# A change to a kernel

A Trainium2 kernel in Tile for eight cores. Each change is traced through the code before it is run; then its result is given, and at the end why.

## The inputs

From the reference program:

~~~python
D_MODEL = 1024
BATCH = 1
SEQ = 512
DEPTH = 1
CHUNK = 64
CONV_CH = D_MODEL
CONV_K = 31
D_INNER = 2 * D_MODEL
HEAD_DIM = 64
N_HEADS = D_INNER // HEAD_DIM
N_GROUPS = 8
HEADS_PER_GROUP = N_HEADS // N_GROUPS
D_STATE = 128
SSM_CONV_K = 4
XBC_CH = D_INNER + 2 * N_GROUPS * D_STATE
FFN_HIDDEN = ((8 * D_MODEL // 3 + 255) // 256) * 256
RMS_EPS = 1e-6
LN_EPS = 1e-5
OFF_Z = 2 * CONV_CH
OFF_XBC = OFF_Z + D_INNER
OFF_DT = OFF_XBC + XBC_CH
OFF_GATE = OFF_DT + N_HEADS
IN_COLS = OFF_GATE + 2 * D_MODEL
kernel_name = "hybrid_conformer_ssd_block"
_drawn_inputs = setup_float32
def setup_float32(seed: int = 0) -> dict:
    key = jax.random.key(0)
    ks = jax.random.split(key, 24)
    f32 = jnp.float32
    def nrm(k, shape, scale):
        return jax.random.normal(k, shape, f32) * scale
    def gain(k, n):
        return 1.0 + 0.05 * jax.random.normal(k, (DEPTH, n), f32)
    u = jax.random.uniform(ks[13], (DEPTH, N_HEADS), f32)
    dt0 = jnp.exp(u * (math.log(0.1) - math.log(1e-3)) + math.log(1e-3))
    dt_bias = dt0 + jnp.log(-jnp.expm1(-dt0))
    a_log = jnp.log(jax.random.uniform(ks[14], (DEPTH, N_HEADS), f32, 1.0, 16.0))
    return {
        "x": nrm(ks[0], (BATCH, SEQ, D_MODEL), 1.0),
        "mix_pre_g": gain(ks[1], D_MODEL),
        "w_in": nrm(ks[2], (DEPTH, D_MODEL, IN_COLS), D_MODEL ** -0.5),
        "gate_b": nrm(ks[3], (DEPTH, 2 * D_MODEL), 0.02),
        "glu_b": nrm(ks[4], (DEPTH, 2 * CONV_CH), 0.02),
        "conv_dw_w": nrm(ks[5], (DEPTH, CONV_K, CONV_CH), CONV_K ** -0.5),
        "conv_dw_b": nrm(ks[6], (DEPTH, CONV_CH), 0.02),
        "conv_ln_g": gain(ks[7], CONV_CH),
        "conv_ln_b": nrm(ks[8], (DEPTH, CONV_CH), 0.02),
        "conv_pw_w": nrm(ks[9], (DEPTH, CONV_CH, D_MODEL), CONV_CH ** -0.5),
        "conv_pw_b": nrm(ks[10], (DEPTH, D_MODEL), 0.02),
        "ssm_conv_w": nrm(ks[11], (DEPTH, SSM_CONV_K, XBC_CH), SSM_CONV_K ** -0.5),
        "ssm_conv_b": nrm(ks[12], (DEPTH, XBC_CH), 0.02),
        "dt_bias": dt_bias,
        "a_log": a_log,
        "d_skip": 1.0 + 0.1 * jax.random.normal(ks[15], (DEPTH, N_HEADS), f32),
        "ssm_norm_g": gain(ks[16], D_INNER),
        "ssm_out_w": nrm(ks[17], (DEPTH, D_INNER, D_MODEL), D_INNER ** -0.5),
        "w_out": nrm(ks[18], (DEPTH, D_MODEL, D_MODEL), D_MODEL ** -0.5),
        "mix_post_g": gain(ks[19], D_MODEL),
        "ffn_pre_g": gain(ks[20], D_MODEL),
        "w_gate_up": nrm(ks[21], (DEPTH, D_MODEL, 2 * FFN_HIDDEN), D_MODEL ** -0.5),
        "w_down": nrm(ks[22], (DEPTH, FFN_HIDDEN, D_MODEL), FFN_HIDDEN ** -0.5),
        "ffn_post_g": gain(ks[23], D_MODEL),
    }
def setup_float32(seed=0):
    import zlib
    import numpy as np
    out = dict(_drawn_inputs(seed))
    spreads = {}
    factors = {'gate_b': 8.0,
     'glu_b': 5.604,
     'conv_dw_b': 3.211,
     'conv_ln_b': 6.83,
     'conv_pw_b': 4.181,
     'ssm_conv_b': 2.961}
    for name, (base, spread) in spreads.items():
        noise = np.random.default_rng([zlib.crc32(name.encode()), seed]).standard_normal(out[name].shape)
        drawn = base * np.exp(spread * noise) if base else spread * noise
        out[name] = jnp.asarray(drawn.astype(out[name].dtype))
    for name, factor in factors.items():
        out[name] = (out[name] * factor).astype(out[name].dtype)
    return out
def setup_inputs():
    return {k: jnp.asarray(v).astype(jnp.bfloat16) for k, v in setup_float32(0).items()}
~~~

## The kernel

This version passes the check below.

~~~python
import math
from concourse import mybir, bass
BF = mybir.dt.bfloat16
F32 = mybir.dt.float32
AF = mybir.ActivationFunctionType
ALU = mybir.AluOpType
CORES = ("core_a", "core_b", "hbm")
G = [list(range(8))]
D = 1024
HID = 352
OFF_Z, OFF_XBC, OFF_DT, OFF_GATE = 2048, 4096, 8192, 8224
def input_shard_spec():
    return {
        "x": (None, CORES, None),
        "conv_dw_w": (None, None, CORES),
        "conv_dw_b": (None, CORES),
        "dt_bias": (None, CORES),
        "a_log": (None, CORES),
        "d_skip": (None, CORES),
        "ssm_norm_g": (None, CORES),
        "w_down": (None, CORES, None),
    }
def kernel(tc, ins, outs):
    nc = tc.nc
    pe, dve, act, pool, sp = nc.tensor, nc.vector, nc.scalar, nc.gpsimd, nc.sync
    pid = sp.partition_id()
    out = outs[0]
    w_in = ins["w_in"][0]
    def kpn(ap):
        return ap.rearrange("(k p) n -> p k n", p=128)
    ET = mybir.EngineType
    SYNC = mybir.DependencyInfo(mybir.DependencyClass.Sync, mybir.DependencyReason.DATA)
    def after(load, trig):
        tc.add_manual_dep(load.ins, trig.ins.name, SYNC, reason="send first")
    with (
        tc.sbuf_pool(name="sb", bufs=1) as sb,
        tc.psum_pool(name="ps", bufs=1) as ps,
        tc.manual_schedule(engines={ET.PE, ET.Activation, ET.Pool, ET.SP, ET.DVE}),
    ):
        def acc(shape=(128, 512), dt=F32, name="acc"):
            return ps.tile(list(shape), dt, name=name, tag="acc", bufs=2)
        def cv(shape=(128, 512), dt=F32, name="cv"):
            return ps.tile(list(shape), dt, name=name, tag="cv", bufs=4)
        def ms(shape=(128, 512), dt=F32, name="ms"):
            return ps.tile(list(shape), dt, name=name, tag="ms", bufs=2)
        def T(shape, dt, name, tag=None):
            return sb.tile(list(shape), dt, name=name, tag=tag or name)
        act.preload_act_table_set("natural_log_exp_and_others")
        xs = T([64, D], BF, "xs")
        act.dma_start(out=xs[:], in_=ins["x"][0])
        vec = T([48, 128], BF, "vec")
        VEC = ["mix_pre_g", "conv_ln_g", "conv_ln_b", "mix_post_g", "ffn_pre_g", "ffn_post_g"]
        act.dma_start(out=vec[0:8, :], in_=ins["mix_pre_g"][0].rearrange("(k p) -> k p", p=128))
        wa = sb.tile([128, 8, 1024], BF, name="wa", tag="wa")
        wx = wa[:, :, 0:512]
        wz = wa[:, :, 512:768]
        wglu = wa[:, :, 768:1024].rearrange("p k (q c) -> p k q c", q=2)
        wdt = T([128, 8, 32], BF, "wdt")
        sp.dma_start(out=wz, in_=kpn(w_in[:, bass.ds(pid * 256 + OFF_Z, 256)]))
        ident = T([128, 128], BF, "ident")
        tri = T([128, 128], BF, "tri")
        trg = T([128, 128], BF, "trg")
        ones = T([128, 512], BF, "ones")
        omean = T([128, 128], BF, "omean")
        epsr = T([128, 1], F32, "epsr")
        epsl = T([128, 1], F32, "epsl")
        dve.memset(ones[:], 1.0)
        dve.memset(wdt[:], 0.0)
        sp.dma_start(out=wdt[:, :, 0:4], in_=kpn(w_in[:, bass.ds(pid * 4 + OFF_DT, 4)]))
        wn4 = T([4, 512], BF, "wn4")
        cw = ins["ssm_conv_w"][0]
        def two(v):
            return v.rearrange("(r n) -> r n", r=2)[:, bass.ds(pid * 128, 128)]
        sp.dma_start(out=wn4[:, 0:256], in_=cw[:, bass.ds(pid * 256, 256)])
        sp.dma_start(out=wn4[:, 256:512].rearrange("j (r n) -> j r n", r=2),
                     in_=cw[:, 2048:4096].rearrange("j (r n) -> j r n", r=2)[:, :, bass.ds(pid * 128, 128)])
        pv = T([10, 128], BF, "pv")
        cb = ins["ssm_conv_b"][0]
        sp.dma_start(out=pv[0:2, :], in_=cb[bass.ds(pid * 256, 256)].rearrange("(a p) -> a p", p=128))
        sp.dma_start(out=wx[:, :, 0:256], in_=kpn(w_in[:, bass.ds(pid * 256 + OFF_XBC, 256)]))
        pool.memset(epsr[:], 1e-6)
        pool.affine_select(out=ident[:], in_=ones[:, 0:128], pattern=[[-1, 128]], compare_op=ALU.is_equal,
                           fill=0.0, base=0, channel_multiplier=1)
        hrow = T([1, 3, 4], BF, "hrow")
        for i, n in enumerate(["a_log", "d_skip"]):
            pool.dma_start(out=hrow[:, 1 + i, :], in_=ins[n][:, :])
        dtb = T([128, 1], BF, "dtb")
        dve.memset(dtb[:], 0.0)
        pool.dma_start(out=dtb[0:4, :], in_=ins["dt_bias"].rearrange("a h -> h a"))
        pool.affine_select(out=tri[:], in_=ones[:, 0:128], pattern=[[1, 128]], compare_op=ALU.is_ge,
                           fill=0.0, base=0, channel_multiplier=-1)
        pool.affine_select(out=trg[:], in_=ones[:, 0:128], pattern=[[-1, 128]], compare_op=ALU.is_gt,
                           fill=0.0, base=0, channel_multiplier=1)
        dve.memset(omean[:], 1.0 / D)
        dve.memset(epsl[:], 1e-5)
        xb = T([128, 4, 515], BF, "xb")
        vp = T([128, 542], BF, "vp")
        dve.memset(xb[:, :, 0:3], 0.0)
        dve.memset(vp[:, 0:30], 0.0)
        d32 = T([128, 32], BF, "d32")
        for r in range(4):
            s = slice(32 * r, 32 * r + 32)
            dve.tensor_copy(d32[s, :], ident[s, s])
        sel = T([128, 4], F32, "sel")
        dve.tensor_copy(sel[:], d32[:, 0:4])
        dtbf = T([128, 1], F32, "dtbf")
        zrow = T([1, 128], BF, "zrow")
        dve.memset(zrow[:], 0.0)
        def warm(n):
            w = ms(name="warm")
            for _ in range(n):
                pe.matmul(w[:], lhsT=ones[:, 0:128], rhs=ones[:], start=True, stop=True)
        warm(7)
        junk = T([64, D], BF, "junk")
        ssq = T([64, 2], F32, "ssq")
        act.activation(junk[:, 0:512], xs[:, 0:512], AF.Square, accum_out=ssq[:, 0:1])
        dve.scalar_tensor_tensor(junk[:, 512:D], xs[:, 512:D], 1.0, xs[:, 512:D], ALU.mult, ALU.mult, accum_out=ssq[:, 1:2])
        ssb = T([64, 1], F32, "ssb")
        dve.tensor_scalar(ssb[:], ssq[:, 1:2], 1.0 / D, 1e-6, ALU.mult, ALU.add)
        lnx = T([64, 1], F32, "lnx")
        rsx = T([64, 1], F32, "rsx")
        act.activation(lnx[:], ssq[:, 0:1], AF.Ln, scale=1.0 / D, bias=ssb[:])
        act.activation(rsx[:], lnx[:], AF.Exp, scale=-0.5)
        dgx = T([64, 64], BF, "dgx")
        vecp = ms([128, 64], BF, "vecp")
        g0 = T([128, 8], F32, "g0")
        pe.transpose(vecp[:, 0:8], vec[0:8, :], ident[0:8, 0:8])
        dve.tensor_copy(g0[:], vecp[:, 0:8])
        dve.tensor_scalar(dgx[:], ident[0:64, 0:64], rsx[:], None, ALU.mult)
        hp = [ms([128, 4, 64], F32, "hp") for _ in range(2)]
        hm = [T([128, 4, 64], BF, f"hm{q}") for q in range(2)]
        hg = [sb.tile([128, 8, 4, 64], BF, name=f"hg{q}", tag=f"hg{q}") for q in range(2)]
        with tc.collective(replica_groups=G, shared_outs=[hg[0][:], hg[1][:]], sems=2) as c:
            for q in range(2):
                for k in range(4):
                    kk = 4 * q + k
                    pe.matmul(hp[q][:, k, :], lhsT=xs[:, 128 * kk:128 * kk + 128], rhs=dgx[:], start=True, stop=True)
                trig = dve.tensor_tensor(hm[q][:], hp[q][:],
                                  g0[:, 4 * q:4 * q + 4].unsqueeze(2).to_broadcast([128, 4, 64]), ALU.mult)
                inc = c.remote_dma_broadcast_einops(hg[q][:], hm[q][:], remote_sem=c.sems[q], repeat="R p k t -> S p R k t")
            for q in range(2):
                c.wait_inc(c.sems[q], inc, acquire=[hg[q][:]])
        warm(4)
        def h(k):
            return hg[k // 4][:, :, k % 4, :]
        ld = []
        for q in range(2):
            ld.append(sp.dma_start(out=wx[:, :, 256 + 128 * q:384 + 128 * q],
                                   in_=kpn(w_in[:, bass.ds(pid * 128 + OFF_XBC + 2048 + 1024 * q, 128)])))
        for l in ld:
            after(l, trig)
        sp.dma_start(out=pv[2:4, :], in_=two(cb[2048:4096]))
        sp.dma_start(out=pv[6:8, :], in_=two(ins["glu_b"][0]))
        sp.dma_start(out=pv[8:10, :], in_=two(ins["gate_b"][0]))
        pool.dma_start(out=pv[4:6, :], in_=ins["ssm_norm_g"][0].rearrange("(a p) -> a p", p=128))
        st31 = T([32, 128], BF, "st31")
        pool.dma_start(out=st31[0:31, :], in_=ins["conv_dw_w"][0])
        pool.dma_start(out=st31[31:32, :], in_=ins["conv_dw_b"][:, :])
        for i, n in enumerate(VEC):
            if i:
                pool.dma_start(out=vec[8 * i:8 * i + 8, :], in_=ins[n][0].rearrange("(k p) -> k p", p=128))
        pwb = T([128, D], BF, "pwb")
        pool.memset(pwb[:], 0.0)
        pool.dma_start(out=pwb[0:1, :], in_=ins["conv_pw_b"][:, :])
        for q in (1, 0):
            sp.dma_start(out=wglu[:, :, q, :], in_=kpn(w_in[:, bass.ds(pid * 128 + 1024 * q, 128)]))
        wg = T([128, 8, 2, 128], BF, "wg")
        for q in range(2):
            sp.dma_start(out=wg[:, :, q, :], in_=kpn(w_in[:, bass.ds(pid * 128 + OFF_GATE + 1024 * q, 128)]))
        wpw = sb.tile([128, 8, D], BF, name="wpw", tag="wpw")
        wso = sb.tile([128, 16, D], BF, name="wso", tag="wso")
        for q in range(2):
            sp.dma_start(out=wpw[:, 4 * q:4 * q + 4, :], in_=kpn(ins["conv_pw_w"][0, 512 * q:512 * q + 512, :]))
        for q in range(4):
            sp.dma_start(out=wso[:, 4 * q:4 * q + 4, :], in_=kpn(ins["ssm_out_w"][0, 512 * q:512 * q + 512, :]))
        hr_ps = ms([128, 512], F32, "hr_ps")
        dtp = hr_ps[:, 0:16].rearrange("p (c h) -> p c h", c=4)
        alp = hr_ps[:, 16:24].rearrange("p (c h) -> p c h", c=2)
        for i in range(2):
            pe.matmul(alp[:, i, :], lhsT=ones[0:1, 0:128], rhs=hrow[:, 1 + i, :], start=True, stop=True)
        dve.tensor_copy(dtbf[:], dtb[:])
        eal = T([128, 4], F32, "eal")
        act.activation(eal[:], alp[:, 0, :], AF.Exp)
        dsk = T([128, 4], F32, "dsk")
        dve.tensor_copy(dsk[:], alp[:, 1, :])
        dgd = [T([128, 128], BF, f"dgd{r}") for r in range(2)]
        for r in range(2):
            for q in range(2):
                s = slice(64 * q, 64 * q + 64)
                dve.tensor_scalar(dgd[r][s, :], ident[s, :], dsk[s, 2 * r + q:2 * r + q + 1], None, ALU.mult)
        zr = [T([128, 512], BF, f"zr{r}") for r in range(2)]
        za = [cv(name="za") for r in range(2)]
        for q in range(2):
            for r in range(2):
                for k in range(4 * q, 4 * q + 4):
                    pe.matmul(za[r][:], lhsT=wz[:, k, 128 * r:128 * r + 128], rhs=h(k), start=(k == 0), stop=(k == 7))
        dtps = cv(name="dtps")
        for k in range(8):
            o = 32 * (k % 4)
            pe.matmul(dtps[o:o + 32, :], lhsT=wdt[:, k, :], rhs=h(k), start=(k < 4), stop=(k >= 4), tile_position=(0, o))
        dtq = T([128, 512], F32, "dtq")
        act.activation(dtq[:], dtps[:], AF.Identity, bias=dtbf[:])
        for r in range(2):
            act.copy(zr[r][:], za[r][:])
        dta = T([128, 4, 4], F32, "dta")
        dt = T([128, 4, 4], F32, "dt")
        dA = T([128, 4, 4], BF, "dA")
        R = sb.tile([128, 4, 4, 128], BF, name="R", tag="R")
        dec = T([128, 2, 4, 4], F32, "dec")
        decp = hr_ps[:, 32:64].rearrange("p (a c h) -> p a c h", a=2, c=4)
        LEM = sb.tile([128, 3, 4, 4, 128], BF, name="LEM", tag="LEM")
        L, E, M = LEM[:, 0], LEM[:, 1], LEM[:, 2]
        def steps():
            for c in range(4):
                pe.matmul(dtp[:, c, :], lhsT=dtq[:, 128 * c:128 * c + 128], rhs=sel[:], start=True, stop=True)
            act.activation(dta[:], dtp, AF.Abs)
            act.activation(dta[:], dta[:], AF.Exp, scale=-1.0)
            act.activation(dta[:], dta[:], AF.Ln, bias=1.0)
            dve.scalar_tensor_tensor(dt[:], dtp, 0.0, dta[:], ALU.max, ALU.add)
            dve.scalar_tensor_tensor(dA[:], dt[:], -1.0, eal[:].unsqueeze(1).to_broadcast([128, 4, 4]), ALU.mult, ALU.mult)
            for hh in (0, 3, 1, 2):
                eng = pool if hh == 3 else dve
                eng.tensor_tensor(R[:, hh], tri[:].unsqueeze(1).to_broadcast([128, 4, 128]),
                                  dA[:, :, hh].unsqueeze(2).to_broadcast([128, 4, 128]), ALU.mult)
        def decays(hh):
            sg = cv([128, 512], F32, "sg")
            pe.matmul(sg[:], lhsT=trg[:], rhs=R[:, hh], start=True, stop=True)
            act.activation(L[:, hh], sg[:].rearrange("p (c l) -> p c l", c=4), AF.Exp)
            eg = cv([128, 512], F32, "eg")
            pe.matmul(eg[:], lhsT=ones[:, 0:128], rhs=R[:, hh], start=True, stop=True)
            act.activation(E[:, hh], eg[:].rearrange("p (c l) -> p c l", c=4), AF.Exp)
        wn4c = T([4, 4, 128], BF, "wn4c")
        dw4 = T([128, 16, 32], BF, "dw4")
        pc = T([128, 10], F32, "pc")
        gbh = T([128, 3], F32, "gbh")
        w31 = T([128, 32], F32, "w31")
        dw31 = T([128, 32, 32], BF, "dw31")
        vc = T([128, 6, 8], F32, "vc")
        gbc = T([128, 5, 8, 64], BF, "gbc")
        def params():
            dve.tensor_copy(wn4c[:].rearrange("j c (r i) -> j c r i", r=4),
                            wn4[:].rearrange("j (r c i) -> j c r i", r=4, c=4))
            st4p = cv([128, 128], BF, "st4p")
            for c in range(4):
                pe.transpose(st4p[:, 4 * c:4 * c + 4], wn4c[:, c, :], ident[0:4, 0:4])
            pe.transpose(st4p[:, 16:26], pv[:], ident[0:10, 0:10])
            pe.transpose(st4p[:, 32:64], st31[:], ident[0:32, 0:32])
            pe.transpose(st4p[:, 64:112], vec[:], ident[0:48, 0:48])
            w4 = T([128, 16], F32, "w4")
            dve.tensor_copy(w4[:], st4p[:, 0:16])
            dve.tensor_tensor(dw4[:], d32[:].unsqueeze(1).to_broadcast([128, 16, 32]),
                              w4[:].unsqueeze(2).to_broadcast([128, 16, 32]), ALU.mult)
            dve.tensor_copy(pc[:], st4p[:, 16:26])
            dve.tensor_scalar(gbh[:], pc[:, 7:10], 0.5, None, ALU.mult)
            dve.tensor_scalar(w31[:, 0:31], st4p[:, 32:63], 0.5, None, ALU.mult)
            dve.tensor_copy(w31[:, 31:32], st4p[:, 63:64])
            dve.tensor_copy(vc[:], st4p[:, 64:112].rearrange("p (a k) -> p a k", a=6))
            pool.tensor_tensor(dw31[:], d32[:].unsqueeze(1).to_broadcast([128, 32, 32]),
                               w31[:].unsqueeze(2).to_broadcast([128, 32, 32]), ALU.mult)
            for i in range(5):
                pool.tensor_copy(gbc[:, i], vc[:, 1 + i, :].unsqueeze(2).to_broadcast([128, 8, 64]))
        def proj(w, a=None, ks=range(8)):
            a = acc() if a is None else a
            for k in ks:
                pe.matmul(a[:], lhsT=w(k), rhs=h(k), start=(k == 0), stop=(k == 7))
            return a
        def xbc_proj(c):
            a = acc()
            for k in range(8):
                for r in range(4):
                    pe.matmul(a[32 * r:32 * r + 32, :], lhsT=wx[:, k, 128 * r + 32 * c:128 * r + 32 * c + 32], rhs=h(k),
                              start=(k == 0), stop=(k == 7), tile_position=(0, 32 * r))
            if c % 2:
                dve.tensor_copy(xb[:, c, 3:515], a[:])
            else:
                act.copy(xb[:, c, 3:515], a[:])
        xbc_proj(0)
        steps()
        xbc_proj(1)
        xbc_proj(2)
        pe.matmul(decp[:, 0], lhsT=trg[:], rhs=dA[:], start=True, stop=True)
        pe.matmul(decp[:, 1], lhsT=ones[:, 0:128], rhs=dA[:], start=True, stop=True)
        act.activation(dec[:], decp, AF.Exp)
        params()
        dj = T([128, 6, 4], F32, "dj")
        dve.tensor_copy(dj[:, 0:3], dec[:, 0, 0:3])
        dve.tensor_tensor(dj[:, 3:5], dj[:, 0:2], dec[:, 1, 1:3], ALU.mult)
        dve.tensor_tensor(dj[:, 5], dj[:, 3], dec[:, 1, 2], ALU.mult)
        decays(0)
        decays(1)
        xbc_proj(3)
        decays(2)
        decays(3)
        ag = proj(lambda k: wglu[:, k, 1, :])
        for hh in range(4):
            dve.tensor_tensor(L[:, hh], L[:, hh], tri[:].unsqueeze(1).to_broadcast([128, 4, 128]), ALU.mult)
        cps = [cv(name="c4") for _ in range(4)]
        for j in range(4):
            for c in range(4):
                for r in range(4):
                    pr = slice(32 * r, 32 * r + 32)
                    pe.matmul(cps[r][32 * c:32 * c + 32, :], lhsT=dw4[pr, 4 * c + j, :], rhs=xb[pr, c, j:j + 512],
                              start=(j == 0), stop=(j == 3), tile_position=(32 * r, 32 * c))
        act.preload_act_table_set("silu_and_others")
        tg = T([128, 512], BF, "tg")
        act.activation(tg[:], ag[:], AF.Tanh, scale=0.5, bias=gbh[:, 0:1])
        dve.tensor_scalar(tg[:], tg[:], 1.0, None, ALU.add)
        xbc = [T([128, 512], BF, f"xbc{r}") for r in range(4)]
        for r in (3, 0, 1, 2):
            act.activation(xbc[r][:], cps[r][:], AF.Silu, bias=pc[:, r:r + 1])
        xT, bT, cT = xbc[0:2], xbc[2], xbc[3]
        Cs = sb.tile([128, 4, 4, 128], BF, name="Cs", tag="Cs")
        cT3 = cT[:].rearrange("p (c l) -> p c l", c=4)
        for hh in range(4):
            (pool if hh > 1 else dve).tensor_tensor(Cs[:, hh], E[:, hh], cT3, ALU.mult)
        av = proj(lambda k: wglu[:, k, 0, :])
        xtp = acc([128, 4, 4, 64], BF, "xtp")
        for c in range(4):
            for r in range(2):
                pe.transpose(xtp[:, c, 2 * r:2 * r + 2, :], xT[r][:, 128 * c:128 * c + 128], ident[:])
        cbp = ms(name="cbp")
        for c in range(4):
            s = slice(128 * c, 128 * c + 128)
            pe.matmul(cbp[:, s], lhsT=bT[:, s], rhs=cT[:, s], start=True, stop=True)
        btp = ms([128, 3, 128], BF, "btp")
        for c in range(3):
            pe.transpose(btp[:, c, :], bT[:, 128 * c:128 * c + 128], ident[:])
        cbm = T([128, 4, 128], BF, "cbm")
        act.copy(cbm[:], cbp[:].rearrange("p (c l) -> p c l", c=4))
        btok = T([128, 3, 128], BF, "btok")
        act.copy(btok[:], btp[:])
        dve.scalar_tensor_tensor(vp[:, 30:542], av[:], pc[:, 6:7], tg[:], ALU.add, ALU.mult)
        vS = T([128, 8, 64], BF, "vS")
        gS = T([128, 8, 2, 64], BF, "gS")
        yS = T([128, 8, 2, 64], BF, "yS")
        vR = T([128, 8, 64], BF, "vR")
        gR = T([128, 8, 2, 64], BF, "gR")
        yR = T([128, 8, 2, 64], BF, "yR")
        xdt = T([128, 4, 4, 64], BF, "xdt")
        xde = T([128, 6, 4, 64], BF, "xde")
        dve.tensor_tensor(xdt[:].rearrange("p c h q -> p (c h) q"), xtp[:].rearrange("p c h q -> p (c h) q"),
                          dt[:].rearrange("p c h -> p (c h)").unsqueeze(2).to_broadcast([128, 16, 64]), ALU.mult)
        def decayed(eng, j, n):
            eng.tensor_tensor(xde[:, j:j + n].rearrange("p c h q -> p (c h) q"), xdt[:, 0:n].rearrange("p c h q -> p (c h) q"),
                              dj[:, j:j + n].rearrange("p c h -> p (c h)").unsqueeze(2).to_broadcast([128, 4 * n, 64]), ALU.mult)
        decayed(pool, 3, 2)
        decayed(dve, 0, 3)
        decayed(dve, 5, 1)
        for hh in (0, 1, 2):
            dve.tensor_tensor(M[:, hh], L[:, hh], cbm[:], ALU.mult)
        pool.tensor_tensor(M[:, 3], L[:, 3], cbm[:], ALU.mult)
        sz = T([128, 2, 512], BF, "sz")
        for r in range(2):
            act.activation(sz[:, r], zr[r][:], AF.Silu)
        act.preload_act_table_set("natural_log_exp_and_others")
        vps = [cv(name="c31") for _ in range(4)]
        def taps(m):
            for c in range(4):
                j = 4 * m + c
                for r in range(4):
                    pr = slice(32 * r, 32 * r + 32)
                    rhs = ones[pr, :] if j == 31 else vp[pr, j:j + 512]
                    pe.matmul(vps[r][32 * c:32 * c + 32, :], lhsT=dw31[pr, j, :], rhs=rhs,
                              start=(m == 0), stop=(m == 7), tile_position=(32 * r, 32 * c))
        for m in range(8):
            taps(m)
        S = T([128, 3, 4, 64], BF, "S")
        Tp = [ms([128, 2, 4, 64], F32, "Tp") for _ in range(2)]
        for j, cs in enumerate((((0, 0),), ((0, 3), (1, 1)), ((0, 5), (1, 4), (2, 2)))):
            for n, (c, sl) in enumerate(cs):
                pe.matmul(Tp[j // 2][:, j % 2], lhsT=btok[:, c, :], rhs=xde[:, sl], start=(n == 0), stop=(n == j))
        vpart = T([128, 4, 512], BF, "vpart")
        act.copy(vpart[:, 0, :], vps[0][:])
        act.copy(S[:, 0:2], Tp[0][:])
        act.copy(S[:, 2], Tp[1][:, 0])
        for r in range(1, 4):
            if r < 2:
                act.copy(vpart[:, r, :], vps[r][:])
            else:
                dve.tensor_copy(vpart[:, r, :], vps[r][:])
        yg = [T([128, 2, 256], BF, f"yg{r}") for r in range(2)]
        yn = [T([128, 2, 256], BF, f"yn{r}") for r in range(2)]
        ysq = [T([128, 2, 256], BF, f"ysq{r}") for r in range(2)]
        wo = sb.tile([128, 8, D], BF, name="wo", tag="wa")
        wgu = sb.tile([128, 8, 2, HID], BF, name="wgu", tag="LEM")
        wd = T([128, 3, D], BF, "wd")
        wgup = ins["w_gate_up"][0]
        def bc64(t):
            return t.unsqueeze(1).to_broadcast([128, 8, 64])
        with tc.collective(replica_groups=G, shared_outs=[vR[:], gR[:], yR[:]], sems=3) as col:
            Y = [acc([128, 2, 256], F32, "Y") for _ in range(2)]
            for f in range(2):
                y = Y[f]
                for r in range(2):
                    pe.matmul(y[:, r, :], lhsT=dgd[r][:], rhs=xT[r][:, 256 * f:256 * f + 256], start=(r == 0), stop=True,
                              skip_group_check=True)
                for r in range(2):
                    for c in (2 * f, 2 * f + 1):
                        s = slice(128 * (c % 2), 128 * (c % 2) + 128)
                        for q in range(2):
                            pe.matmul(y[64 * q:64 * q + 64, r, s], lhsT=xdt[:, c, 2 * r + q, :], rhs=M[:, 2 * r + q, c, :],
                                      start=False, stop=True, tile_position=(0, 64 * q), skip_group_check=True)
            for f in range(2):
                y = Y[f]
                for r in range(2):
                    for c in (2 * f, 2 * f + 1):
                        s = slice(128 * (c % 2), 128 * (c % 2) + 128)
                        for q in range(2):
                            if c:
                                pe.matmul(y[64 * q:64 * q + 64, r, s], lhsT=S[:, c - 1, 2 * r + q, :], rhs=Cs[:, 2 * r + q, c, :],
                                          start=False, stop=True, tile_position=(0, 64 * q), skip_group_check=True)
                dve.tensor_tensor(yg[f][:], y[:], sz[:, :, 256 * f:256 * f + 256], ALU.mult)
                dve.tensor_tensor(ysq[f][:], yg[f][:], yg[f][:], ALU.mult)
            vsum = cv(name="vsum")
            for r in range(4):
                pe.matmul(vsum[32 * r:32 * r + 32, :], lhsT=d32[:], rhs=vpart[:, r, :], start=True, stop=True,
                          tile_position=(0, 32 * r))
            act.copy(vS[:], vsum[:].rearrange("p (s t) -> p s t", s=8))
            iv = col.remote_dma_broadcast_einops(vR[:], vS[:], remote_sem=col.sems[0], rearrange="R p S f -> S p R f")
            for f in range(2):
                for r in range(2):
                    dve.tensor_scalar(yn[f][:, r], yg[f][:, r], pc[:, 4 + r:5 + r], None, ALU.mult)
            yms = [cv([128, 256], F32, "yms") for _ in range(2)]
            yln = [T([128, 256], F32, f"yln{f}") for f in range(2)]
            yrs = [T([128, 256], BF, f"yrs{f}") for f in range(2)]
            def yrstd(f):
                for r in range(2):
                    pe.matmul(yms[f][:], lhsT=ones[:, 0:128], rhs=ysq[f][:, r], start=(r == 0), stop=(r == 1))
                act.activation(yln[f][:], yms[f][:], AF.Ln, scale=1.0 / 256, bias=epsr[:])
                act.activation(yrs[f][:], yln[f][:], AF.Exp, scale=-0.5)
            def ysend(f):
                return dve.tensor_tensor(yS[:, 4 * f:4 * f + 4].rearrange("p s r t -> p r s t"),
                                         yn[f][:].rearrange("p r (s t) -> p r s t", s=4),
                                         yrs[f][:].rearrange("p (s t) -> p s t", s=4).unsqueeze(1).to_broadcast([128, 2, 4, 64]), ALU.mult)
            yrstd(0)
            ysend(0)
            gc = proj(lambda k: wg[:, k, 0, :], acc(), range(4))
            yrstd(1)
            col.wait_inc(col.sems[0], iv, acquire=[vR[:]])
            mu = ms([128, 64], F32, "mu")
            for k in range(8):
                pe.matmul(mu[:], lhsT=omean[:], rhs=vR[:, k, :], start=(k == 0), stop=(k == 7))
            xc = T([128, 8, 64], BF, "xc")
            dve.tensor_tensor(xc[:], vR[:], bc64(mu[:]), ALU.subtract)
            ysent = ysend(1)
            iy = col.remote_dma_broadcast_einops(yR[:], yS[:], remote_sem=col.sems[1], rearrange="R p S q f -> S p R q f")
            after(sp.dma_start(out=wo[:, 0:4, :], in_=kpn(ins["w_out"][0, 0:512, :])), ysent)
            xq = T([128, 8, 64], BF, "xq")
            act.activation(xq[:], xc[:], AF.Square)
            proj(lambda k: wg[:, k, 0, :], gc, range(4, 8))
            gs = proj(lambda k: wg[:, k, 1, :], acc(), range(4))
            va = ms([128, 64], F32, "va")
            for k in range(8):
                pe.matmul(va[:], lhsT=omean[:], rhs=xq[:, k, :], start=(k == 0), stop=(k == 7))
            proj(lambda k: wg[:, k, 1, :], gs, range(4, 8))
            vl = T([128, 64], F32, "vl")
            vr = T([128, 64], BF, "vr")
            act.activation(vl[:], va[:], AF.Ln, bias=epsl[:])
            act.activation(vr[:], vl[:], AF.Exp, scale=-0.5)
            act.preload_act_table_set("silu_and_others")
            u1 = T([128, 8, 64], BF, "u1")
            dve.tensor_tensor(u1[:], xc[:], gbc[:, 0], ALU.mult)
            dve.tensor_tensor(u1[:], u1[:], bc64(vr[:]), ALU.mult)
            dve.tensor_tensor(u1[:], u1[:], gbc[:, 1], ALU.add)
            vs = T([128, 8, 64], BF, "vs")
            for q, g in enumerate((gc, gs)):
                gsent = act.activation(gS[:, :, q, :], g[:].rearrange("p (s t) -> p s t", s=8), AF.Tanh, scale=0.5, bias=gbh[:, 1 + q:2 + q])
            act.activation(vs[:], u1[:], AF.Silu)
            col.wait_inc(col.sems[1], iy, acquire=[yR[:]])
            ig = col.remote_dma_broadcast_einops(gR[:], gS[:], remote_sem=col.sems[2], rearrange="R p S q f -> S p R q f")
            after(sp.dma_start(out=wo[:, 4:8, :], in_=kpn(ins["w_out"][0, 512:1024, :])), gsent)
            for q in range(2):
                after(sp.dma_start(out=wgu[:, :, q, :], in_=kpn(wgup[:, bass.ds(pid * HID + 2816 * q, HID)])), gsent)
            sp.dma_start(out=wd[:, 0:2, :], in_=kpn(ins["w_down"][0, 0:256, :]))
            sp.dma_start(out=wd[0:96, 2, :], in_=ins["w_down"][0, 256:352, :])
            act.preload_act_table_set("natural_log_exp_and_others")
            xTp = ms([128, 8, 64], BF, "xTp")
            for k in range(8):
                pe.transpose(xTp[:, k, :], xs[:, 128 * k:128 * k + 128], ident[0:64, 0:64])
            xTs = T([128, 8, 64], BF, "xTs")
            act.copy(xTs[:], xTp[:])
            wop = [cv([128, 4, 64], F32, "wop") for _ in range(2)]
            for t in wop:
                pe.matmul(t[:].rearrange("p a b -> p (a b)"), lhsT=zrow[:], rhs=ones[0:1, 0:256], start=True, stop=True)
            mx = T([128, 8, 64], BF, "mx")
            def halves(q):
                sl = slice(4 * q, 4 * q + 4)
                return sl, [(m, slice(128 * m, 128 * m + 128)) for m in range(4 * q, 4 * q + 4)]
            so = []
            for q in range(2):
                so.append(cv([128, 4, 64], F32, "so"))
                for m, s in halves(q)[1]:
                    for k in range(16):
                        pe.matmul(so[q][:, m % 4, :], lhsT=wso[:, k, s], rhs=yR[:, k // 2, k % 2, :], start=(k == 0), stop=(k == 15))
            xsq = T([128, 8, 64], BF, "xsq", "junk")
            act.activation(xsq[:], xTs[:], AF.Square)
            sxx = ms([128, 64], F32, "sxx")
            for k in range(8):
                pe.matmul(sxx[:], lhsT=omean[:], rhs=xsq[:, k], start=(k == 0), stop=(k == 7))
            sxe = T([128, 64], F32, "sxe")
            dve.tensor_scalar(sxe[:], sxx[:], 1e-6, None, ALU.add)
            xg = T([128, 8, 64], BF, "xg", "ysq1")
            pool.tensor_tensor(xg[:], xTs[:], gbc[:, 3], ALU.mult)
            col.wait_inc(col.sems[2], ig, acquire=[gR[:]])
        for q in range(2):
            sl = halves(q)[0]
            dve.scalar_tensor_tensor(mx[:, sl], gR[:, sl, 1, :], 1.0, so[q][:], ALU.add, ALU.mult)
        mc = T([128, 8, 64], BF, "mc")
        for q in range(2):
            sl, ml = halves(q)
            po = acc([128, 4, 64], F32, "po")
            for m, s in ml:
                for k in range(8):
                    pe.matmul(po[:, m % 4, :], lhsT=wpw[:, k, s], rhs=vs[:, k, :], start=(k == 0), stop=False)
                pe.matmul(po[:, m % 4, :], lhsT=pwb[:, s], rhs=ones[:, 0:64], start=False, stop=True)
            dve.scalar_tensor_tensor(mc[:, sl], gR[:, sl, 0, :], 1.0, po[:], ALU.add, ALU.mult)
            dve.tensor_tensor(mx[:, sl], mx[:, sl], mc[:, sl], ALU.add)
        for kh in range(2):
            for m in range(8):
                s = slice(128 * m, 128 * m + 128)
                for k in range(4 * kh, 4 * kh + 4):
                    pe.matmul(wop[m // 4][:, m % 4, :], lhsT=wo[:, k, s], rhs=mx[:, k, :], start=False, stop=(k == 7),
                              skip_group_check=True)
        def rstd(src, n, name):
            sm = ms([128, n], F32, name + "s")
            qs = []
            for j, (p, scale2) in enumerate(src):
                q = T([128, p.shape[1], n], BF, f"{name}q{j}")
                act.activation(q[:], p, AF.Square, scale=scale2)
                qs += [q[:, k, :] for k in range(p.shape[1])]
            for k in range(8):
                pe.matmul(sm[:], lhsT=omean[:], rhs=qs[k], start=(k == 0), stop=(k == 7))
            l = T([128, n], F32, name + "l")
            r = T([128, n], BF, name + "r")
            act.activation(l[:], sm[:], AF.Ln, bias=epsr[:])
            act.activation(r[:], l[:], AF.Exp, scale=-0.5)
            return r
        q1 = [T([128, 4, 64], BF, f"q1{q}") for q in range(2)]
        wv = T([128, 8, 64], BF, "wv", "yg0")
        w2 = T([128, 8, 64], BF, "w2", "yg1")
        xw = T([128, 8, 64], BF, "xw", "yn0")
        wvg = T([128, 8, 64], BF, "wvg", "yn1")
        for q in range(2):
            sl = halves(q)[0]
            act.activation(q1[q][:], wop[q][:], AF.Square, scale=0.5)
            dve.scalar_tensor_tensor(wv[:, sl], wop[q][:], 0.5, gbc[:, 2, sl], ALU.mult, ALU.mult)
            pool.tensor_tensor(wvg[:, sl], wv[:, sl], gbc[:, 3, sl], ALU.mult)
            dve.tensor_tensor(xw[:, sl], wv[:, sl], xTs[:, sl], ALU.mult)
        act.activation(w2[:, 0:4], wv[:, 0:4], AF.Square)
        dve.tensor_tensor(w2[:, 4:8], wv[:, 4:8], wv[:, 4:8], ALU.mult)
        s1 = ms([128, 64], F32, "s1")
        s23 = acc([128, 2, 64], F32, "s23")
        for k in range(8):
            pe.matmul(s1[:], lhsT=omean[:], rhs=q1[k // 4][:, k % 4], start=(k == 0), stop=(k == 7))
        l1 = T([128, 64], F32, "l1")
        r1 = T([128, 64], BF, "r1")
        act.activation(l1[:], s1[:], AF.Ln, bias=epsr[:])
        act.activation(r1[:], l1[:], AF.Exp, scale=-0.5)
        for i, t in enumerate((xw, w2)):
            for k in range(8):
                pe.matmul(s23[:, i], lhsT=omean[:], rhs=t[:, k], start=(k == 0), stop=(k == 7))
        sv = T([128, 64], F32, "sv")
        x1 = T([128, 8, 64], BF, "x1")
        x1g = T([128, 8, 64], BF, "x1g", "ysq0")
        dve.tensor_tensor(x1g[:, 0:4], wvg[:, 0:4], r1[:].unsqueeze(1).to_broadcast([128, 4, 64]), ALU.mult)
        dve.tensor_tensor(sv[:], s23[:, 1], r1[:], ALU.mult)
        dve.tensor_tensor(x1g[:, 4:8], wvg[:, 4:8], r1[:].unsqueeze(1).to_broadcast([128, 4, 64]), ALU.mult)
        dve.scalar_tensor_tensor(sv[:], s23[:, 0], 2.0, sv[:], ALU.mult, ALU.add)
        dve.tensor_tensor(x1g[:, 0:4], x1g[:, 0:4], xg[:, 0:4], ALU.add)
        dve.tensor_tensor(sv[:], sv[:], r1[:], ALU.mult)
        dve.tensor_tensor(x1g[:, 4:8], x1g[:, 4:8], xg[:, 4:8], ALU.add)
        dve.tensor_tensor(sv[:], sv[:], sxe[:], ALU.add)
        l2 = T([128, 64], F32, "l2")
        r2 = T([128, 64], BF, "r2")
        act.activation(l2[:], sv[:], AF.Ln)
        act.activation(r2[:], l2[:], AF.Exp, scale=-0.5)
        warm(11)
        act.preload_act_table_set("silu_and_others")
        h2 = [T([128, n, 32], BF, f"h2{q}") for q, n in enumerate((4, 4, 8))]
        h2a = sb.tile([128, 2, 8, 4, 32], BF, name="h2a", tag="hg0")
        h2g = [h2a[:, 0], h2a[:, 1]]
        h2g.append(sb.tile([128, 8, 8, 32], BF, name="h2g2", tag="hg1"))
        fS2 = [sb.tile([128, 2, 8, 4, 32], BF, name=f"fS{n}", tag=n) for n in ("Cs", "R")]
        fS = [fS2[q // 2][:, q % 2] for q in range(4)]
        fR = [T([128, 8, 4, 32], BF, f"fR{q}") for q in range(4)]
        oS = [T([32, D], BF, f"oS{q}") for q in range(2)]
        oR = [sb.tile([32, 8, D], BF, name=f"oR{q}", tag="wso" if q else "wpw") for q in range(2)]
        fa = [T([128, 3, 256], BF, f"fa{q}") for q in range(2)]
        W = (128, 128, 96)
        with tc.collective(replica_groups=G, shared_outs=[h2a[:], h2g[2][:]] + [t[:] for t in fR + oR], sems=9) as col:
            def hid(q, ch):
                for i in ch:
                    w = W[i]
                    pg = acc([128, 2, 256], F32, "gu")
                    for u in range(2):
                        for k in range(8):
                            pe.matmul(pg[0:w, u, :], lhsT=wgu[:, k, u, 128 * i:128 * i + w], rhs=h2g[2][:, :, k, :] if q else h2g[k // 4][:, :, k % 4, :],
                                      start=(k == 0), stop=(k == 7))
                    fs = sb.tile([128, 256], BF, name="fs", bufs=2)
                    act.activation(fs[0:w, :], pg[0:w, 0, :], AF.Silu)
                    dve.tensor_tensor(fa[q][0:w, i, :], fs[0:w, :], pg[0:w, 1, :], ALU.mult)
            def down(q, p):
                t = 2 * q + p
                for b in range(2):
                    a = cv([128, 2, 256], F32, "dn")
                    for mm in range(2):
                        m = 4 * p + 2 * b + mm
                        for i, w in enumerate(W):
                            pe.matmul(a[:, mm, :], lhsT=wd[0:w, i, 128 * m:128 * m + 128], rhs=fa[q][0:w, i, :], start=(i == 0), stop=(i == 2))
                    o = fS[t][:, :, 2 * b:2 * b + 2, :]
                    a3 = a[:].rearrange("p m (s t) -> p s m t", s=8)
                    if b:
                        act.copy(o, a3)
                    else:
                        dve.tensor_copy(o, a3)
                return col.remote_dma_broadcast_einops(fR[t][:], fS[t][:], remote_sem=col.sems[2 + t], rearrange="R p S q f -> S p R q f")
            fp = [None, None]
            def collect(q, p, inc):
                t = 2 * q + p
                col.wait_inc(col.sems[2 + t], inc, acquire=[fR[t][:]])
                if not p:
                    fp[q] = ms([128, 8, 32], F32, "fp")
                for r in range(8):
                    pe.matmul(fp[q][:, 4 * p:4 * p + 4, :], lhsT=ident[:], rhs=fR[t][:, r], start=(r == 0), stop=(r == 7))
            def norm(q):
                tl = slice(32 * q, 32 * q + 32)
                t3 = T([128, 8, 32], BF, f"t3{q}")
                r3 = rstd([(fp[q][:], 1.0)], 32, f"r3{q}")
                dve.tensor_tensor(t3[:], fp[q][:], gbc[:, 4, :, tl], ALU.mult)
                dve.tensor_tensor(t3[:], t3[:], r3[:].unsqueeze(1).to_broadcast([128, 8, 32]), ALU.mult)
                dve.tensor_tensor(t3[:], t3[:], x1[:, :, tl], ALU.add)
                return t3
            def send(q, t3):
                for b in range(2):
                    op = acc([32, 512], BF, "op")
                    for k in range(4):
                        pe.transpose(op[:, 128 * k:128 * k + 128], t3[:, 4 * b + k, :], ident[:])
                    if b:
                        act.copy(oS[q][:, 512:1024], op[:])
                    else:
                        dve.tensor_copy(oS[q][:, 0:512], op[:])
                return col.remote_dma_broadcast_einops(oR[q][:], oS[q][:], remote_sem=col.sems[6 + q], repeat="R p f -> S p R f")
            ih = []
            for i, (q, ks) in enumerate(((0, slice(0, 4)), (0, slice(4, 8)), (1, slice(0, 8)))):
                tl = slice(32 * q, 32 * q + 32)
                n = ks.stop - ks.start
                dve.tensor_tensor(h2[i][:], x1g[:, ks, tl], r2[:, tl].unsqueeze(1).to_broadcast([128, n, 32]), ALU.mult)
                ih.append(col.remote_dma_broadcast_einops(h2g[i][:], h2[i][:], remote_sem=col.sems[(0, 1, 8)[i]], repeat="R p k t -> S p R k t"))
            dve.tensor_tensor(x1[:], wv[:], bc64(r1[:]), ALU.mult)
            dve.tensor_tensor(x1[:], x1[:], xTs[:], ALU.add)
            col.wait_inc(col.sems[0], ih[0], acquire=[h2g[0][:]])
            col.wait_inc(col.sems[1], ih[1], acquire=[h2g[1][:]])
            hid(0, (0, 1, 2))
            col.wait_inc(col.sems[8], ih[2], acquire=[h2g[2][:]])
            hid(1, (0,))
            i0 = down(0, 0)
            i0 = down(0, 1)
            hid(1, (1, 2))
            act.preload_act_table_set("natural_log_exp_and_others")
            collect(0, 0, i0)
            collect(0, 1, i0)
            i1 = down(1, 0)
            t3 = norm(0)
            i1 = down(1, 1)
            io = send(0, t3)
            collect(1, 0, i1)
            collect(1, 1, i1)
            t3 = norm(1)
            io = send(1, t3)
            o4 = out[0].rearrange("(r q t) d -> q t r d", r=8, q=2)
            for q in range(2):
                col.wait_inc(col.sems[6 + q], io, acquire=[oR[q][:]])
                sp.dma_start(out=o4[q], in_=oR[q][:])
~~~

## The check

Each version is built for the chip and then run in the instruction-level simulator with its race detector on. The run must end, and the outputs must be finite and agree with the reference within bounds. A version can fail by a data race, a semaphore race, a deadlock, NaN or inf, wrong values, a read of memory that it has not written, or a refusal by the build. The simulator fills memory that was never written with NaN and refuses most reads of bytes that still belong to an earlier tile. Tile gives a tile its slot at its first write; tiles of one tag take their slots in the order in which the code first writes them, while other ready work may be reordered; a deadlock over slots is found when the kernel is built. The race detector takes semaphore waits and drains, with what follows from them, as order. Queue order serves between TensorE's matmuls and transposes, except in the row-tile case below; on another engine it does not order a compute instruction's write after an earlier compute instruction's read, whatever the distance. It also counts as data races, when nothing orders them, two engines on one PSUM bank and 32-partition quadrant, reads included; two matmuls from different row tiles of one tiling mode into one bank and quadrant; and two Pool instructions in which different Q7 cores both read or both write the same 16 partitions, the cores being counted from each operand's start partition. A wait on an engine's compute instruction covers its earlier compute instructions. Most reads of SBUF or PSUM bytes last written under another tensor's name are refused, padding included.

## Change 1, to the kernel above

~~~diff
--- before.py
+++ after.py
@@ -1,5 +1,6 @@
 import math
 from concourse import mybir, bass
+from concourse.libnrt import PhysicalAddress, get_dma_mask_from_physical, logical_to_physical_core_id
 BF = mybir.dt.bfloat16
 F32 = mybir.dt.float32
 AF = mybir.ActivationFunctionType
@@ -8,6 +9,13 @@
 G = [list(range(8))]
 D = 1024
 HID = 352
+def route_to_first(arm):
+    rank = arm.logical % 8
+    base = arm.logical - rank
+    dst = logical_to_physical_core_id(base, arm.node_id_4)
+    masks = [get_dma_mask_from_physical(logical_to_physical_core_id(base + r, arm.node_id_4), dst) for r in range(8)]
+    pa = PhysicalAddress.from_phys(dst, node_id=arm.node_id_4)
+    return rank, pa.pnc, pa.rid, masks[rank], sum(bin(m).count("1") for m in masks)
 OFF_Z, OFF_XBC, OFF_DT, OFF_GATE = 2048, 4096, 8192, 8224
 def input_shard_spec():
     return {
@@ -615,6 +623,7 @@
                         dve.tensor_copy(o, a3)
                 return col.remote_dma_broadcast_einops(fR[t][:], fS[t][:], remote_sem=col.sems[2 + t], rearrange="R p S q f -> S p R q f")
             fp = [None, None]
+            o4 = out[0].rearrange("(r q t) d -> q t r d", r=8, q=2)
             def collect(q, p, inc):
                 t = 2 * q + p
                 col.wait_inc(col.sems[2 + t], inc, acquire=[fR[t][:]])
@@ -639,7 +648,13 @@
                         act.copy(oS[q][:, 512:1024], op[:])
                     else:
                         dve.tensor_copy(oS[q][:, 0:512], op[:])
-                return col.remote_dma_broadcast_einops(oR[q][:], oS[q][:], remote_sem=col.sems[6 + q], repeat="R p f -> S p R f")
+                for arm in tc.SwitchCoreId([ET.Pool, ET.SP], n=128):
+                    rank, pnc, rid, mask, inc = route_to_first(arm)
+                    col.remote_dma(oR[q][:, rank, :], oS[q][:], remote_sem=col.sems[6 + q], pid=pnc, routing_id=rid,
+                                   dma_engine_mask=mask)
+                    if rank == 0:
+                        col.wait_inc(col.sems[6 + q], inc, acquire=[oR[q][:]])
+                        sp.dma_start(out=o4[q], in_=oR[q][:])
             ih = []
             for i, (q, ks) in enumerate(((0, slice(0, 4)), (0, slice(4, 8)), (1, slice(0, 8)))):
                 tl = slice(32 * q, 32 * q + 32)
@@ -662,12 +677,8 @@
             i1 = down(1, 0)
             t3 = norm(0)
             i1 = down(1, 1)
-            io = send(0, t3)
+            send(0, t3)
             collect(1, 0, i1)
             collect(1, 1, i1)
             t3 = norm(1)
-            io = send(1, t3)
-            o4 = out[0].rearrange("(r q t) d -> q t r d", r=8, q=2)
-            for q in range(2):
-                col.wait_inc(col.sems[6 + q], io, acquire=[oR[q][:]])
-                sp.dma_start(out=o4[q], in_=oR[q][:])
+            send(1, t3)
~~~

### Trace

1. The hunks, in order.
 - The import adds `PhysicalAddress`, `get_dma_mask_from_physical` and `logical_to_physical_core_id`.
 - `route_to_first(arm)` returns the rank, the target's physical core and routing id, this rank's DMA mask and the summed mask bits. No memory is touched.
 - `o4` moves up within the collective. Its expression is unchanged.
 - In `send`, one broadcast becomes a `SwitchCoreId` on Pool and SP with 128 arms. Each arm has one `col.remote_dma` into `oR[q][:, rank, :]` on `col.sems[6 + q]`. Rank 0 arms also have a wait and the store to `o4[q]`.
 - The tail drops both `wait_inc` calls and both stores, and `io` disappears.
 No pool tag, tile shape or PSUM allocation changes.

2. The rank arithmetic. For `arm.logical` 0, `rank` is 0 and `base` is 0. For 5, `rank` is 5 and `base` is 0. For 127, `rank` is 7 and `base` is 120. `dst` is always the physical form of `base`, so all eight members of a block of eight choose the same target. `G = [list(range(8))]` is one group of eight, and the list comprehension runs over its eight ranks. Whether the run numbers its cores from a multiple of 8 is not printed. If it starts at 0, rank equals the group index.

3. Slot agreement. The old line was `repeat="R p f -> S p R f"`, which put sender R's [32, 1024] block at `oR[q][:, R, :]` on each receiver S. The new destination is `oR[q][:, rank, :]`, also [32, 1024], from `oS[q][:]` of shape [32, 1024]. Ranks 0, 3 and 7 fill elements 0..1023, 3072..4095 and 7168..8191 of each partition's 8192. The eight blocks cover the tile once and do not overlap. Core 0 sends to itself as well, so block 0 is written. The rearrangement `(r q t) d -> q t r d` gives [32, 8, 1024] for each q, matching `oR[q]`, and token order is unchanged.

4. The count. Does the wait cover all eight arrivals? `inc` is `sum(bin(m).count("1") for m in masks)`, one increment per engine selected by each sender, over eight senders. If a mask had 16 bits, the total would be 128; with 2 bits each it would be 16. The Trainium skill's DMA page says that each participating engine's last descriptor is an ordered +1 to the semaphore, landing after that engine's data. It also says that a normal SWDGE transfer posts from all 16 engines. How a masked remote DMA posts is not printed. The sum agrees with one increment per selected engine. A wait for the complete sum cannot pass before all data lands, so no subset of senders can satisfy it under that reading.

5. Semaphore sharing. `sems=9` gives indices 0 to 8. Indices 0, 1 and 8 serve h2; 2 to 5 serve fR; 6 and 7 serve oR. `send(0)` uses 6 and `send(1)` uses 7, each once per executed arm. Only one arm runs on a core, so the 128 textual uses are one increment set and, on core 0, one wait. On cores 1 to 7 semaphores 6 and 7 receive nothing and are waited on by nothing. That closes a mixing of halves.

6. The early wait as a possible deadlock. Core 0 now waits on `sems[6]` inside `send(0)`, before `collect(1, 0, i1)`. Can any peer's first send need something that core 0 issues after that wait? The order is `i1 = down(1, 0)`, `t3 = norm(0)`, `i1 = down(1, 1)`, `send(0, t3)`. Peer 5's `send(0)` needs `fp[0]`, made from `fR[0]` and `fR[1]`, whose broadcasts are issued in `down(0, 0)` and `down(0, 1)`. Core 0 has issued those and both q=1 broadcasts before it enters the arm. Nothing a peer needs for its first send is behind core 0's wait.

7. The second half. After the arm, core 0 collects `fR[2]` and `fR[3]`, which all peers issued before their own `send(0)`. It then runs `norm(1)` and `send(1)`. Peers need core 0's blocks of `fR[2]` and `fR[3]`, already issued. Peers do not wait for core 0 at semaphores 6 or 7 at all. The wait graph has no cycle in the printed lines; core 0 only reaches its later work after the slowest first send.

8. Operands in the arms. `oS[q]` is written by DVE for columns 0..511 and by ScalarE for columns 512..1023, both before the switch and under its own name. The DMA touches SBUF only, never PSUM. The switch names Pool and SP. The store is on SP. The engines behind `col.remote_dma` and `col.wait_inc` are not printed; if either used a third engine the switch would be short of it. Synchronisation across the switch is Tile's to generate, since Tile creates the semaphores for its tracked accesses.

9. Reuse of `wpw` and `wso`. `oR[0]` has tag `wpw` and `oR[1]` tag `wso`; one tile is 8 × 1024 × 2 = 16 KiB per partition, and fits the `wpw` slot exactly. The last readers are the PE loops of `po` and `so`. Both tiles stay in `shared_outs` of the collective, which is the declaration under which peers may write. The new sends go through the same `col` object, so the readiness protocol is the collective's; its code is not printed. On cores 1 to 7 no remote data enters these tiles, and nothing there reads them, so no unwritten byte is read.

10. Store against arrival. On core 0 the line `col.wait_inc(col.sems[6 + q], inc, acquire=[oR[q][:]])` stands directly before `sp.dma_start(out=o4[q], in_=oR[q][:])`. The `acquire` names the whole tile read by the store, so the read is ordered after arrival. The store of q=0 and the store of q=1 touch different rows of `out`. Moving the first earlier creates no overlap with `send(1)`, which uses `oS[1]` and `oR[1]`.

11. Cores 1 to 7 no longer write `out`. Does the check read it there? Before the change every core stored the complete [512, 1024] result, so the output was replicated rather than sharded. `input_shard_spec` describes inputs only. Whether the comparison takes one copy or all eight is not printed. If it takes all, unwritten DRAM would read as NaN. If it takes the first core's copy, the result is whole. The change's routing to the first rank fits the latter, but that is no proof.

12. Weighing. The printed lines give matching shapes, complete block coverage, one wait per half and no cross-core cycle. The riskiest access is core 0's store from `oR[q]`; the preceding `wait_inc` with the summed count closes it, provided one increment arrives per mask bit. The main remaining risks are the unwritten copies of `out` on seven cores, and the builder's handling of a remote DMA and a wait inside the switch. No printed line makes either fail. The forecast is a pass with moderate confidence.

Verdict before the run: it passes the check (chance of passing: 66 in 100).

### Result

The version passed the check.

## Why change 1 passed

A near version read memory that it had not written, or went out of bounds:

~~~text
concourse.bass_interp.WorkerFailure: Worker process crashed during simulation: 2 (exit code 1), 3 (exit code 1), 4 (exit code 1), 5 (exit code 1), 6 (exit code 1), 7 (exit code 1), 8 (exit code 1)
Worker 2 raised RuntimeError: Attempt to read data for sbuf tensor oR0_1332 (id: 136) accessed memory that's potentially conflicting with
- wpw_228 (line 178, id: 41)
(The other workers' errors are in this exception's `raised`, and on stderr.)
~~~

From that version to this one:

~~~diff
--- before.py
+++ after.py
@@ -624,4 +624,5 @@
                 return col.remote_dma_broadcast_einops(fR[t][:], fS[t][:], remote_sem=col.sems[2 + t], rearrange="R p S q f -> S p R q f")
             fp = [None, None]
+            o4 = out[0].rearrange("(r q t) d -> q t r d", r=8, q=2)
             def collect(q, p, inc):
                 t = 2 * q + p
@@ -648,5 +649,5 @@
                     else:
                         dve.tensor_copy(oS[q][:, 0:512], op[:])
-                for arm in tc.SwitchCoreId([ET.Pool], n=128):
+                for arm in tc.SwitchCoreId([ET.Pool, ET.SP], n=128):
                     rank, pnc, rid, mask, inc = route_to_first(arm)
                     col.remote_dma(oR[q][:, rank, :], oS[q][:], remote_sem=col.sems[6 + q], pid=pnc, routing_id=rid,
@@ -654,4 +655,5 @@
                     if rank == 0:
                         col.wait_inc(col.sems[6 + q], inc, acquire=[oR[q][:]])
+                        sp.dma_start(out=o4[q], in_=oR[q][:])
             ih = []
             for i, (q, ks) in enumerate(((0, slice(0, 4)), (0, slice(4, 8)), (1, slice(0, 8)))):
@@ -681,5 +683,2 @@
             t3 = norm(1)
             send(1, t3)
-            o4 = out[0].rearrange("(r q t) d -> q t r d", r=8, q=2)
-            for q in range(2):
-                sp.dma_start(out=o4[q], in_=oR[q][:])
~~~

The likeliest break was the store `sp.dma_start(out=o4[q], in_=oR[q][:])` on a core that receives nothing. Every sender now routes its block to the rank 0 core, so on ranks 1 to 7 `oR[0]` lies in the slot of tag `wpw` with no new bytes in it.

The near version kept the store in the tail, run by all cores, and its switch held only `ET.Pool`. Seven workers crash, 2 to 8; worker 2 reads `oR0_1332` and meets `wpw_228`. Which rank each worker number means is not printed; seven failures fit ranks 1 to 7.

The passing version puts the store under `if rank == 0:` and adds `ET.SP` so that SP branches too. On rank 0, `acquire=[oR[q][:]]` makes that store wait for `inc`, the summed mask bits of eight senders; the blocks `oR[q][:, rank, :]` cover the tile. `wait_inc` itself executes nothing by default. The original broadcast filled `oR[q]` on every core, which protected the same tail store.

The deciding rule comes from the check and the message: most reads of bytes last written under another tensor's name are refused, this store's among them.

On a chip. No chip run of this version is shown, and a pass in the simulator leaves that open.

The trace in hindsight. The forecast was right. Step 9 decided it: on cores 1 to 7 "nothing there reads them", with step 10 for the arrival on rank 0.

Step 6 is false in "Core 0 now waits on `sems[6]` inside `send(0)`": `wait_inc` executes nothing by default, and it is the store of `oR[0]` that waits there. Step 7 is false likewise in "core 0 only reaches its later work after the slowest first send": `collect(1, 0, i1)` does not depend on that count. Their finding of no cycle stands.

Step 5 is false in "receive nothing and are waited on by nothing": on cores 1 to 7 the join of the switch raises semaphores 6 and 7 to the largest count over the arms, and the end of the kernel waits for every announced count. Its finding that the halves do not mix stands.

The pass settles, for the simulator, the doubts left open on lines not printed: the count of step 4, the engines of step 8, and the seven unstored copies of `out` in step 11.

To carry over. When a broadcast is narrowed to one receiving core, check that every read of the destination tile is narrowed to that core as well, and that the reading engine is among the engines of the core switch.
